# A change to a kernel

A Trainium2 kernel in raw Bass. Each change is traced through the code before it is run; then its result is given, and at the end why.

## The inputs

From the reference program:

~~~python
D_MODEL = 1024
BATCH = 1
SEQ = 1024
DEPTH = 1
PLE_DIM = 256
BLOCK = 128
EPS = 1e-6
ROPE_THETA = 10000.0
RET_HEADS = 4
RET_DK = 128
RET_DV = 128
RET_QKW = RET_HEADS * RET_DK
RET_VW = RET_HEADS * RET_DV
SGU_GROUPS = 4
SGU_GROUP_CH = 128
SGU_WIDTH = SGU_GROUPS * SGU_GROUP_CH
ATT_HEADS = 8
ATT_KV_HEADS = 2
ATT_DH = 64
ATT_GROUP = ATT_HEADS // ATT_KV_HEADS
ATT_QW = ATT_HEADS * ATT_DH
ATT_KVW = ATT_KV_HEADS * ATT_DH
WINDOW = 128
NEG_INF = -1e30
PEER_HEADS = 8
PEER_KEYS = 128
PEER_EXPERTS = PEER_KEYS * PEER_KEYS
PEER_QDIM = 256
PEER_TOPK = 16
IN_WIDTHS = (RET_QKW, RET_QKW, RET_VW, RET_VW,
             SGU_WIDTH, SGU_WIDTH,
             ATT_QW, ATT_KVW, ATT_KVW,
             D_MODEL, D_MODEL, D_MODEL)
D_IN = sum(IN_WIDTHS)
kernel_name = 'hybrid_retention_sgu_swa_peer_encoder'
_drawn_inputs = setup_inputs
def setup_inputs(seed: int = 0) -> dict:
    key = jax.random.key(seed)
    ks = jax.random.split(key, 26)
    nrm = lambda k, shp, sc: jax.random.normal(k, shp, jnp.float32) * sc
    gain = lambda k, shp: 1.0 + 0.05 * jax.random.normal(k, shp, jnp.float32)
    base_decay = jnp.log(2.0 ** (5.0 + jnp.arange(RET_HEADS, dtype=jnp.float32)) - 1.0)
    return {
        'x': nrm(ks[0], (BATCH, SEQ, D_MODEL), 1.0),
        'p': nrm(ks[1], (DEPTH, BATCH, SEQ, PLE_DIM), 1.0),
        'norm_mix': gain(ks[2], (DEPTH, D_MODEL)),
        'w_in': nrm(ks[3], (DEPTH, D_MODEL, D_IN), D_MODEL ** -0.5),
        'ret_decay': base_decay[None, None, :] + nrm(ks[4], (DEPTH, 2, RET_HEADS), 0.1),
        'ret_norm': gain(ks[5], (DEPTH, RET_VW)),
        'sgu_ln_g': gain(ks[6], (DEPTH, SGU_WIDTH)),
        'sgu_ln_b': nrm(ks[7], (DEPTH, SGU_WIDTH), 0.05),
        'sgu_w': nrm(ks[8], (DEPTH, SGU_GROUPS, BLOCK, BLOCK), BLOCK ** -0.5),
        'sgu_b': 1.0 + nrm(ks[9], (DEPTH, SGU_GROUPS, BLOCK), 0.1),
        'att_q_norm': gain(ks[10], (DEPTH, ATT_DH)),
        'att_k_norm': gain(ks[11], (DEPTH, ATT_DH)),
        'att_sink': nrm(ks[12], (DEPTH, ATT_HEADS), 0.5),
        'w_proj_ret': nrm(ks[13], (DEPTH, RET_VW, D_MODEL), RET_VW ** -0.5),
        'w_proj_sgu': nrm(ks[14], (DEPTH, SGU_WIDTH, D_MODEL), SGU_WIDTH ** -0.5),
        'w_proj_att': nrm(ks[15], (DEPTH, ATT_QW, D_MODEL), ATT_QW ** -0.5),
        'w_out': nrm(ks[16], (DEPTH, D_MODEL, D_MODEL), D_MODEL ** -0.5),
        'norm_ffn': gain(ks[17], (DEPTH, D_MODEL)),
        'peer_wq': nrm(ks[18], (DEPTH, D_MODEL, PEER_HEADS * PEER_QDIM), D_MODEL ** -0.5),
        'peer_keys': nrm(ks[19], (DEPTH, PEER_HEADS, 2, PEER_KEYS, PEER_QDIM // 2), (PEER_QDIM // 2) ** -0.5),
        'peer_u': nrm(ks[20], (DEPTH, PEER_EXPERTS, D_MODEL), D_MODEL ** -0.5),
        'peer_v': nrm(ks[21], (DEPTH, PEER_EXPERTS, D_MODEL), PEER_HEADS ** -0.5),
        'norm_ple': gain(ks[22], (DEPTH, D_MODEL)),
        'ple_gate': nrm(ks[23], (DEPTH, D_MODEL, D_MODEL), D_MODEL ** -0.5),
        'ple_proj': nrm(ks[24], (DEPTH, PLE_DIM, D_MODEL), PLE_DIM ** -0.5),
    }
def setup_inputs(seed=0):
    import zlib
    import numpy as np
    out = dict(_drawn_inputs(seed))
    spreads = {}
    factors = {'att_q_norm': 6.827, 'att_k_norm': 6.717, 'att_sink': 8.0, 'norm_ple': 6.931}
    for name, (base, spread) in spreads.items():
        noise = np.random.default_rng([zlib.crc32(name.encode()), seed]).standard_normal(out[name].shape)
        drawn = base * np.exp(spread * noise) if base else spread * noise
        out[name] = __import__('jax').numpy.asarray(drawn.astype(out[name].dtype))
    for name, factor in factors.items():
        out[name] = (out[name] * factor).astype(out[name].dtype)
    return out
~~~

## The kernel

This version passes the check below. Parts that the changes do not touch are left out, as marked.

~~~python
from contextlib import ExitStack
import numpy as np
import concourse.bass as bass
from concourse import mybir
from concourse.alu_op_type import AluOpType as ALU
F32 = mybir.dt.float32
BF16 = mybir.dt.bfloat16
U32 = mybir.dt.uint32
ACT = mybir.ActivationFunctionType
AX = mybir.AxisListType
P = 128
S, D = 1024, 1024
T = S // P
DC = D // P
# ... lines 15 to 19 left out
AH, AKV, AD = 8, 2, 64
AW, AKW = AH * AD, AKV * AD
WIN = 3 * P
NEG = -1e30
PH, PK, PC, TOPK = 8, 128, 128, 16
NSEL = PH * TOPK
CAND = TOPK * TOPK
PLE = 256
HB = 512
KEPT = 3
# ... lines 30 to 36 stand in the diff
    def new(self, nc, name):
        self.taken.append((name, nc.alloc_semaphore(name)))
        return self.taken[-1][1]
    def prime(self, nc):
        for name, semaphore in self.taken:
            if not name.rstrip("0123456789").endswith(("_in", "_step")):
                nc.gpsimd.sem_inc(semaphore, FIRST)
# ... lines 44 to 48 left out
class Order:
    def __init__(self, eng, sem):
        self.eng, self.sem, self.n = eng, sem, 0
    def __call__(self, ins):
        ins.then_inc(self.sem, 1)
        self.n += 1
        self.eng.wait_ge(self.sem, self.n)
    def hold(self):
        self.eng.sem_inc(self.sem, 1)
        self.n += 1
    def turn(self):
        self.hold()
        self.eng.sem_clear(self.sem)
        self.n = 0
def ring(eng, ins, sem, value):
    ins.then_inc(sem, 1)
    eng.wait_ge(sem, value + FIRST)
# ... lines 66 to 69 left out
def matmuls(pe, out, pairs):
    for n, (lhsT, rhs) in enumerate(pairs):
        last = pe.matmul(out, lhsT, rhs, start=(n == 0), stop=(n == len(pairs) - 1))
    return last
# ... lines 74 to 83 left out
class Decays:
    def __init__(self, A, R, sem, sb):
        K = 2 * RH
        self.R, self.K = R, K
        self.Z = {n: sem(n) for n in ("params_in", "lg_ready", "logs_done", "exponents_ready", "exp_done")}
# ... lines 89 to 97 left out
    def loaded(self, eng):
        eng.wait_ge(self.Z["params_in"], 16 * len(self.loads))
# ... lines 100 to 134 left out
def keys_stage(nc, A, R, X):
    NW = 2 * RW + 2 * AKW
    with ExitStack() as ctx:
        sem = lambda n: R["semaphores"].new(nc, "k_" + n)
        sb = lambda n, s: ctx.enter_context(nc.sbuf_tensor("k_" + n, s, F32))
        pb = lambda n, s: ctx.enter_context(nc.psum_tensor("k_" + n, s, F32))
# ... lines 141 to 153 left out
        wk_in, wv_in, wa_in, wp_in, gain_in, x_in, tab_in, pt_in = (sem(n) for n in ("wk_in", "wv_in", "wa_in", "wp_in", "gain_in", "x_in", "tab_in", "pt_in"))
        next_w_in, xnt_out, v_out, kt_out, pp_out = (sem(n) for n in ("next_w_in", "xnt_out", "v_out", "kt_out", "pp_out"))
        Z = {n: sem(n) for n in ("rms_ready square_ready xs_ready xt_done xnt_ready k_done v_done a_done pp_done pp_ready v_ready va_ready k_ready kt_done "
                                 "kt_ready kf_ready kb_ready f_done b_done b_saved f_state ksq_ready kss_ready krms_ready ka_ready kat_done kat_ready "
                                 "eps_ready zeroed dve_step").split()}
        decays = Decays(A, R, sem, sb)
        R["semaphores"].prime(nc)
        block = ctx.enter_context(nc.Block())
        def tiles(eng, tile):
# ... lines 163 to 166 left out
        def _(sp):
            def tile(t, more):
                if more:
                    sp.wait_ge(Z["xs_ready"], t + 1 + FIRST)
                    sp.dma_start(x[:], A["x"][t + 1]).then_inc(x_in, 16)
                sp.wait_ge(Z["xnt_ready"], t + 1 + FIRST)
                sp.dma_start(X["xnt"][t], xnt[:]).then_inc(xnt_out, 16)
                sp.wait_ge(Z["v_ready"], t + 1 + FIRST)
                sp.dma_start(X["v"][t], v[:]).then_inc(v_out, 16)
                sp.wait_ge(Z["pp_ready"], t + 1 + FIRST)
                sp.dma_start(X["pp"][t], pp[:]).then_inc(pp_out, 16)
                if more:
                    sp.dma_start(pt[:], A["p_t"][t + 1]).then_inc(pt_in, 16)
                sp.wait_ge(Z["kt_ready"], t + 1 + FIRST)
                sp.dma_start(X["kt"][t], kt[:]).then_inc(kt_out, 16)
                sp.dma_start(R["w_branches"][:, t, :], A["w_branches_kept"][t]).then_inc(next_w_in, 16)
                if more:
                    sp.wait_ge(Z["ka_ready"], t + 1 + FIRST)
                    sp.dma_start(tab[:], A["rotary"][t + 1]).then_inc(tab_in, 16)
            sp.dma_start(x[:], A["x"][0]).then_inc(x_in, 16)
            decays.load(sp)
            sp.dma_start(w[:, :, 0:RW], A["w_keys"][:, :, 0:RW]).then_inc(wk_in, 16)
            sp.dma_start(w[:, :, RW:2 * RW], A["w_keys"][:, :, RW:2 * RW]).then_inc(wv_in, 16)
            sp.dma_start(tab[:], A["rotary"][0]).then_inc(tab_in, 16)
            sp.dma_start(pt[:], A["p_t"][0]).then_inc(pt_in, 16)
            sp.dma_start(wp[:], A["ple_proj"]).then_inc(wp_in, 16)
            sp.dma_start(w[:, :, 2 * RW:NW], A["w_keys"][:, :, 2 * RW:NW]).then_inc(wa_in, 16)
            sp.dma_start(gain[:], A["att_k_norm"].partition_broadcast(P)).then_inc(gain_in, 16)
# ... lines 195 to 235 left out
        def _(dve):
# ... lines 237 to 288 left out
            dve.wait_ge(gain_in, 16)
            tiles(dve, tile)
        @block.tensor
        def _(pe):
# ... lines 293 to 298 left out
            def tile(t, more):
# ... lines 300 to 309 left out
                for half in range(2):
                    hs = slice(half * HB, (half + 1) * HB)
# ... lines 312 to 328 left out
                for h in range(RH):
                    hs = slice(h * P, (h + 1) * P)
# ... lines 331 to 334 left out
                for h in range(RH):
                    hs = slice(h * P, (h + 1) * P)
# ... lines 337 to 344 left out
def branches_stage(nc, A, R, X):
    Q_A, Q_R, V_S, U_S, G_R = (n * HB for n in range(5))
    with ExitStack() as ctx:
        sem = lambda n: R["semaphores"].new(nc, "b_" + n)
        sb = lambda n, s: ctx.enter_context(nc.sbuf_tensor("b_" + n, s, F32))
        pb = lambda n: ctx.enter_context(nc.psum_tensor("b_" + n, [P, HB], F32))
# ... lines 351 to 368 left out
        par_in, tab_in, kt_in, v_in, mask_in, yt_out = (sem(n) for n in ("par_in", "tab_in", "kt_in", "v_in", "mask_in", "yt_out"))
        xnt_in, w_in, gates_in = sem("xnt_in"), sem("w_in"), sem("gates_in")
# ... lines 371 to 375 left out
        Z = {n: sem(n) for n in names}
# ... lines 377 to 380 left out
        def tiles(eng, tile):
# ... lines 382 to 385 left out
        def _(sp):
            def load(t):
                sp.wait_ge(Z["gr_done"], t + FIRST)
                sp.dma_start(xnt[:], X["xnt"][t].rearrange("p (c n) -> p c n", c=DC)).then_inc(xnt_in, 16)
                sp.wait_ge(Z["qr_ready"], t + FIRST)
                sp.wait_ge(Z["qa_ready"], t + FIRST)
                sp.dma_start(tab[:], A["rotary"][t]).then_inc(tab_in, 16)
                sp.wait_ge(Z["st_done"], t + FIRST)
                sp.dma_start(kt[:], X["kt"][t]).then_inc(kt_in, 16)
                sp.wait_ge(Z["inner_done"], t + FIRST)
                sp.dma_start(v[:], X["v"][t]).then_inc(v_in, 16)
                sp.wait_ge(Z["masked"], t * AH + FIRST)
                sp.dma_start(mask[:], A["window_mask"][t]).then_inc(mask_in, 16)
            def store(t):
# ... lines 400 to 402 left out
                sp.dma_start(X["yt"][t], yt[:]).then_inc(yt_out, 16)
# ... lines 404 to 406 left out
            sp.dma_start(w_last[:], A["w_branches_last"]).then_inc(w_in, 16)
            sp.dma_start(R["ring"][:], A["w_late"][0:2].rearrange("n p c -> p n c")).then_inc(gates_in, 16)
# ... lines 409 to 417 left out
        def _(pe):
            tr = lambda out, x: [pe.transpose(out[:, c * P:(c + 1) * P], x[:, c * P:(c + 1) * P], R["ident"][:]) for c in range(4)][-1]
            def cut(column, out, done):
                late = column // HB >= KEPT
# ... lines 422 to 424 left out
                matmuls(pe, out[:], [(xnt[:, c, :], w(c)) for c in range(DC)]).then_inc(Z[done], 1)
# ... lines 426 to 449 left out
            def scores(t, heads):
                for n in heads:
                    c, half = n // 2, slice(AD * (n % 2), AD * (n % 2) + AD)
                    if n >= 2:
                        pe.wait_ge(Z["masked"], t * AH + n - 1 + FIRST)
                    pe.matmul((p0, p1)[n % 2][:, 0:WIN], qat[half, c * P:(c + 1) * P], win[half, :], start=True, stop=True).then_inc(Z["score_done"], 1)
            def tile(t, before):
# ... lines 457 to 491 left out
                for h in range(RH):
                    hs = slice(h * P, (h + 1) * P)
# ... lines 494 to 507 left out
                for out, done, left, right in ((p5, "inner_done", st, lambda hs: v[:, hs]), (p6, "cross_b_done", qt, lambda hs: R["state_b"][:, t + 1, hs]),
# ... lines 509 to 513 left out
                    for h in range(RH):
                        hs = slice(h * P, (h + 1) * P)
# ... lines 516 to 529 left out
        def _(act):
            def exponentials(t):
                act.wait_ge(Z["max_ready"], t + 1 + FIRST)
                for n in range(AH):
                    ring(act, act.activation(sc[:, n, :], sc[:, n, :], ACT.Exp, bias=att[:, AH + n:AH + n + 1], scale=1.0,
                                             accum_out=att[:, 2 * AH + n:2 * AH + n + 1]), Z["exp_ready"], t * AH + n + 1)
# ... lines 536 to 577 left out
        def _(dve):
# ... lines 579 to 677 left out
            tiles(dve, tile)
            keep_retained(T - 1)
            keep_probs(T - 1, range(AH))
            attended(T - 1)
GROUPS = ((0, 1), (2, 3, 4), (5, 6, 7))
PAIRS = T * NSEL // 2
HEAD_PAIRS = TOPK // 2
RING = 4
# ... lines 686 to 691 stand in the diff
class Job:
    def __init__(self, kind, us, at, n_pa, n_pb, chunk, n_chunks, g=None, i=None, n=None, half=None, j=None, y=None, t=None):
        self.kind, self.us, self.at, self.slot = kind, us, at, None
        self.n_pa, self.n_pb, self.chunk, self.n_chunks = n_pa, n_pb, chunk, n_chunks
        self.pa, self.pb = (), ()
        self.g, self.i, self.n, self.half, self.j, self.y, self.t = g, i, n, half, j, y, t
class Plan:
    def __init__(self):
# ... lines 700 to 709 stand in the diff
        job = Job(kind, us, key, pa, pb, chunk, n_chunks, **at)
        self.jobs.append(job)
        self.of[(kind, *key)] = job
        return job
    def count(self):
        self.jobs.sort(key=lambda job: job.slot)
        self.at = [[] for _ in range(self.n_slots)]
        n_pa = n_pb = 0
        for job in self.jobs:
# ... lines 719 to 723 left out
    def take(self, source, *indices):
        first = len(self.chunks)
        self.chunks += [(source, n) for n in indices]
        return first
    def group(self, g):
        tiles = GROUPS[g]
        k = len(tiles)
        for n in range(UNITS):
            c = self.take("w_late", 3 * n, 3 * n + 1)
            for i in range(k):
                self.add((g, n, i), "gate", 6.9, pa=1, chunk=c, n_chunks=2, g=g, n=n, i=i)
            c = self.take("w_late", 3 * n + 2)
            for i in range(k):
                self.add((g, n, i), "proj", 3.5, pb=1, chunk=c, n_chunks=1, g=g, n=n, i=i)
        for i in range(k):
            self.add((g, i), "turn", 1.8, pb=2, g=g, i=i)
        for half in range(2):
            c = self.take("w_late", 18 + 2 * half, 19 + 2 * half)
            for i in range(k):
                self.add((g, half, i), "out", 6.9, pb=1, chunk=c, n_chunks=2, g=g, half=half, i=i)
        for i in range(k):
            self.add((g, i), "xt", 1.8, pb=2, g=g, i=i)
        y0 = self.n_y
        for y in range(4 * k + 2):
            if y < 4 * k:
                j, i = divmod(y, k)
                if i == 0:
                    c = self.take("w_late", 22 + 2 * j, 23 + 2 * j)
                self.add((g, y), "query", 6.9, pa=1, chunk=c, n_chunks=2, g=g, i=i, j=j, y=y0 + y)
            if 1 <= y <= 4 * k:
                j, i = divmod(y - 1, k)
                self.add((g, y - 1), "qturn", 0.9, pb=1, g=g, i=i, j=j, y=y0 + y - 1)
            if y >= 2:
                j, i = divmod(y - 2, k)
                self.add((g, y - 2), "score", 0.9, pb=1, g=g, i=i, j=j, y=y0 + y - 2)
                self.of["scored", tiles[i], j] = self.jobs[-1]
# ... lines 760 to 766 stand in the diff
                slot, used = slot + 1, 0.0
            if job.kind == "xt":
                slot = max(slot, self.of["out", job.g, 1, job.i].slot + 3)
            job.slot = slot
            used += job.us
            if job is start:
                break
        self.first = slot + 2
        rest = list(jobs)
        us, at = 0.0, float(self.first)
        of_group = [sum(job.us for job in rest if job.g == g) for g in range(len(GROUPS))]
        rate = [PROLOGUE_US] + [0.0] * (len(GROUPS) - 1)
        begin = self.first + of_group[0] / PROLOGUE_US
# ... lines 780 to 799 stand in the diff
        ready = lambda q: self.of["scored", self.order[q][0], self.order[q][1] // 2].slot + 1
        def put(slot, q, part):
            assert slot >= ready(q), (slot, q, ready(q))
            self.parts[slot].append((q, part))
            self.part_slot[q, part] = slot
        for q in range(2):
            for part, after in enumerate((-2, -2, -2, -1)):
                put(self.first + after + q, q, part)
# ... lines 808 to 810 left out
def late_stage(nc, A, R, X):
    plan = Plan()
    with ExitStack() as ctx:
        sem = lambda n: R["semaphores"].new(nc, "l_" + n)
        sb = lambda n, s, d=F32: ctx.enter_context(nc.sbuf_tensor("l_" + n, s, d))
        psum = lambda n, s: ctx.enter_context(nc.psum_tensor("l_" + n, s, F32))
        K = max(len(g) for g in GROUPS)
        rows = sb("rows", [P, SLOTS, 2 * D])
        ring_rest = sb("ring", [P, RING - 2, CHUNK])
# ... lines 820 to 828 stand in the diff
        s_in = sb("s_in", [P, 2, 2, PK])
        hot = sb("hot", [P, TOPK, 2, TOPK])
        top, top_at, top_f = sb("top", [P, 2, TOPK]), sb("top_at", [P, 2, TOPK], U32), sb("top_f", [P, 2, TOPK])
        best, best_at = sb("best", [P, 2, TOPK]), sb("best_at", [P, TOPK], U32)
        part_u, part_f = sb("part_u", [P, 2, TOPK], U32), sb("part_f", [P, 2, TOPK])
        soft, total = sb("soft", [P, 2, TOPK]), sb("total", [P, 2, 3])
        expert, gates = sb("expert", [P, 3, TOPK]), sb("gates", [P, 3, TOPK])
        at = sb("at", [P, 2, TOPK], U32)
        dots, wts = sb("dots", [P, TOPK]), sb("wts", [P, TOPK])
        rms, prms = sb("rms", [P, 3]), sb("prms", [P, 3])
        acc2 = psum("acc2", [P, D])
        pa = [psum(f"pa{n}", [P, HB]) for n in range(2)]
        pb = [psum(f"pb{n}", [P, HB]) for n in range(4)]
# ... lines 842 to 847 left out
        q_of = lambda y: yt[:, (y % 2) * HB:(y % 2 + 1) * HB]
        qt_of = lambda y: yt[:, (2 + y % 2) * HB:(3 + y % 2) * HB]
        so_of = lambda y: yt[:, (4 + y % 2) * HB:(5 + y % 2) * HB]
        chunk = lambda n: R["ring"][:, n % RING, :] if n % RING < 2 else ring_rest[:, n % RING - 2, :]
        wide_chunk = lambda first, c: chunk(first + c // 4).rearrange("p (c n) -> p c n", c=4)[:, c % 4, :]
        nth = lambda g, i: sum(len(group) > i for group in GROUPS[:g + 1])
        n_dve = lambda r: sum(not on_tensor(n) for n in range(r))
        n_pe = lambda r: r - n_dve(r)
        ring_in = [sem(f"ring{n}_in") for n in range(RING)]
# ... lines 857 to 865 stand in the diff
        pa_free, pb_free = [sem(f"pa{n}_free") for n in range(2)], [sem(f"pb{n}_free") for n in range(4)]
        (merged_done, rms_done, rms_ready, xs_ready, prms_done, prms_ready, prstd_ready, out_ready, dve_step, act_step,
         searched, best_ready, parts_ready, converted, neg_ready, exp_ready, sum_ready, gate_ready, chosen, at_ready,
         dot_done, act_done, wts_ready, diag_ready, acc_done, acc2_done, h2_ready, h2t_ready) = (sem(n) for n in (
             "merged_done rms_done rms_ready xs_ready prms_done prms_ready prstd_ready out_ready dve_step act_step "
             "searched best_ready parts_ready converted neg_ready exp_ready sum_ready gate_ready chosen at_ready "
             "dot_done act_done wts_ready diag_ready acc_done acc2_done h2_ready h2t_ready").split())
        block = ctx.enter_context(nc.Block())
        def wait(eng, semaphore, n):
            if n > 0:
                eng.wait_ge(semaphore, n)
# ... lines 877 to 880 left out
        def loaded(eng, n):
            wait(eng, ring_in[n % RING], (n // RING + (n % RING >= 2)) * 16)
# ... lines 883 to 886 left out
        def _(sp):
            def load_chunk(n):
                if n >= RING:
                    before = plan.last_job[n - RING]
                    if before.pa:
                        sp.wait_ge(pa_done, before.pa[-1] + 1)
                    else:
                        sp.wait_ge(pb_done, before.pb[-1] + 1)
                source, at = plan.chunks[n]
                sp.dma_start(chunk(n), A[source][at]).then_inc(ring_in[n % RING], 16)
            def load_group(g):
                if g:
                    k = len(GROUPS[g - 1])
                    sp.wait_ge(pa_done, plan.of["query", g - 1, 4 * k - 1].pa[0] + 1)
                for i, t in enumerate(GROUPS[g]):
                    sp.dma_start(xt[:, i, :], X["xnt"][t]).then_inc(xg_in[i], 16)
# ... lines 903 to 909 left out
            def load_branch(g, n):
                if n > 1:
                    sp.wait_ge(pb_done, plan.of["proj", g, n - 2, len(GROUPS[g]) - 1].pb[0] + 1)
                for i, t in enumerate(GROUPS[g]):
                    sp.dma_start(y_of(n, i), X["yt"][t][:, n % 3 * RW:(n % 3 + 1) * RW]).then_inc(yt_in[n % 2][i], 16)
            def load_x(g):
                for i, t in enumerate(GROUPS[g]):
                    sp.wait_ge(pb_done, plan.of["turn", g, i].pb[-1] + 1)
                    sp.dma_start(merged[:, i, :], A["x"][t]).then_inc(x_in[i], 16)
            def load_keys(g):
                sp.wait_ge(merged_done, sum(len(group) for group in GROUPS[:g + 1]))
                sp.dma_start(keys, A["peer_keys_t"]).then_inc(keys_in, 16)
            def store_normed(g, i):
                sp.wait_ge(xs_ready, sum(len(group) for group in GROUPS[:g]) + i + 1)
                sp.dma_start(X["xn"][GROUPS[g][i]], xt[:, i, :]).then_inc(xn_out[i], 16)
            def load_scores(q):
# ... lines 926 to 928 left out
                wait(sp, searched, q - 1)
                sp.dma_start(s_in[:, q % 2, :, :], X["s"][t][:, h * 2 * PK:(h + 1) * 2 * PK].rearrange("p (a b) -> p a b", a=2)).then_inc(scores_in[q % 2], 16)
            def load_xn(t):
                g = [n for n, group in enumerate(GROUPS) if t in group][0]
                i = GROUPS[g].index(t)
                sp.wait_ge(xn_out[i], nth(g, i) * 16)
                wait(sp, dot_done, (t - 1) * NSEL)
                sp.dma_start(xn[:, t % 2, :], X["xn"][t]).then_inc(xn_in[t % 2], 16)
            def load_h(t):
# ... lines 938 to 951 stand in the diff
                load_chunk(n)
            chunks_at, scores_at, normed_at = ([[] for _ in range(plan.n_slots)] for _ in range(3))
            for g, group in enumerate(GROUPS):
                for i in range(len(group)):
                    normed_at[plan.of["out", g, 1, i].slot + 3].append((g, i))
            for n in range(RING, len(plan.chunks)):
                chunks_at[plan.last_job[n - RING].slot].append(n)
            for q, (t, h) in enumerate(plan.order):
                scores_at[max(plan.part_slot[q - 2, 2] if q > 1 else 0, plan.of["scored", t, h // 2].slot)].append(q)
            for s in range(plan.n_slots):
                for g in range(len(GROUPS)):
                    for n in range(2, UNITS):
                        if s == plan.of["proj", g, n - 2, len(GROUPS[g]) - 1].slot:
                            load_branch(g, n)
                    if s == plan.of["turn", g, len(GROUPS[g]) - 1].slot:
                        load_x(g)
                        load_keys(g)
                    if g and s == plan.of["score", g - 1, 4 * len(GROUPS[g - 1]) - 1].slot:
                        load_group(g)
                for g, i in normed_at[s]:
# ... lines 972 to 979 stand in the diff
                    if s == max(stored, plan.first - 1 if t < 2 else plan.first + (t - 1) * NSEL // 2 + 1):
                        load_xn(t)
                    if s == max(stored, plan.first - 1 if t < 2 else plan.first + (t - 1) * NSEL // 2 + 9):
                        load_h(t)
# ... lines 984 to 993 stand in the diff
        def _(pool):
            def row(r):
                c, n = divmod(r, TOPK)
                if n == 0:
                    pool.wait_ge(chosen, c + 1)
                    pool.tensor_copy(at[:, c % 2, :], expert[:, c % 3, :]).then_inc(at_ready, 1)
                    pool.wait_ge(at_ready, c + 1)
                if r >= SLOTS:
                    if on_tensor(r - SLOTS):
                        pool.wait_ge(acc2_done, n_pe(r - SLOTS) + 1)
                    else:
                        pool.wait_ge(acc_done, n_dve(r - SLOTS) + 1)
                pool.indirect_dma_start(out=rows[:, r % SLOTS, :], out_offset=None, in_=A["peer_uv"],
                                        in_offset=bass.IndirectOffsetOnAxis(ap=at[:, c % 2, n:n + 1], axis=0)).then_inc(row_in[r % SLOTS], 16)
            for r in range(T * NSEL):
                row(r)
            for k in range(SLOTS):
                pool.wait_ge(row_in[k], len(range(k, T * NSEL, SLOTS)) * 16)
        @block.tensor
        def _(pe):
            def into_pa(n):
                wait(pe, pa_free[n % 2], n // 2)
                return pa[n % 2]
            def into_pb(n):
                wait(pe, pb_free[n % 4], n // 4)
                return pb[n % 4]
            def turn8(job, x_c):
                for half in range(2):
                    out = into_pb(job.pb[half])
                    for c in range(4):
                        last = pe.transpose(out[:, c * P:(c + 1) * P], x_c(half * 4 + c), R["ident"][:])
                    last.then_inc(pb_done, 1)
            def gate(job):
# ... lines 1027 to 1031 left out
                matmuls(pe, into_pa(job.pa[0])[:], [(xt[:, job.i, c * P:(c + 1) * P], wide_chunk(job.chunk, c)) for c in range(DC)]).then_inc(pa_done, 1)
            def proj(job):
# ... lines 1034 to 1036 left out
                matmuls(pe, into_pb(job.pb[0])[:], [(y_of(job.n, job.i)[:, c * P:(c + 1) * P], wide_chunk(job.chunk, c)) for c in range(4)]).then_inc(pb_done, 1)
            def turn(job):
                pe.wait_ge(merged_done, sum(len(group) for group in GROUPS[:job.g]) + job.i + 1)
                turn8(job, lambda c: merged[:, job.i, c * P:(c + 1) * P])
            def out(job):
# ... lines 1042 to 1046 left out
                matmuls(pe, into_pb(job.pb[0])[:], [(mt(job.i)[:, c * P:(c + 1) * P], wide_chunk(job.chunk, c)) for c in range(DC)]).then_inc(pb_done, 1)
            def turn_normed(job):
                pe.wait_ge(xs_ready, sum(len(group) for group in GROUPS[:job.g]) + job.i + 1)
                turn8(job, lambda c: xt[:, job.i, c * P:(c + 1) * P])
            def query(job):
# ... lines 1052 to 1056 left out
                matmuls(pe, into_pa(job.pa[0])[:], [(xt[:, job.i, c * P:(c + 1) * P], wide_chunk(job.chunk, c)) for c in range(DC)]).then_inc(pa_done, 1)
# ... lines 1058 to 1062 left out
                last.then_inc(pb_done, 1)
            def score(job):
                pe.wait_ge(keys_in, 16 * (job.g + 1))
                freed_pb(pe, qturn_of[job.y].pb[0])
                o = into_pb(job.pb[0])
                for c in range(4):
                    last = pe.matmul(o[:, c * P:(c + 1) * P], qt_of(job.y)[:, c * P:(c + 1) * P], keys[:, job.j * 4 + c, :], start=True, stop=True)
# ... lines 1070 to 1083 stand in the diff
                if first:
                    wait(pe, h2_ready, r // NSEL)
                for half in range(2):
                    hs = slice(half * HB, (half + 1) * HB)
                    ins = pe.matmul(acc2[:, hs], diag[n_pe(r) % DIAGS][:], rows[:, r % SLOTS, D + half * HB:D + (half + 1) * HB], start=first, stop=last)
                ins.then_inc(acc2_done, 1)
            query_of = {job.y: job for job in plan.jobs if job.kind == "query"}
            qturn_of = {job.y: job for job in plan.jobs if job.kind == "qturn"}
            programs = {"gate": gate, "proj": proj, "turn": turn, "out": out, "xt": turn_normed, "query": query, "qturn": turn_query, "score": score,
# ... lines 1093 to 1102 left out
        def _(act):
            order = Order(act, act_step)
            def sigmoid_gate(job):
                act.wait_ge(pa_done, job.pa[0] + 1)
                if job.n:
                    freed_pb(act, plan.of["proj", job.g, job.n - 1, job.i].pb[0])
                act.activation(sg(job.i), pa[job.pa[0] % 2][:], ACT.Sigmoid).then_inc(pa_free[job.pa[0] % 2], 1)
            def keep_merged(job):
                for half in range(2):
                    n = job.pb[half]
                    act.wait_ge(pb_done, n + 1)
                    act.copy(mt(job.i)[:, half * HB:(half + 1) * HB], pb[n % 4][:]).then_inc(pb_free[n % 4], 1)
            def norm(g, i):
                k = sum(len(group) for group in GROUPS[:g]) + i
                freed_pb(act, plan.of["out", g, 1, i].pb[0])
                wait(act, rms_ready, k)
                act.activation(xt[:, i, :], merged[:, i, :], ACT.Square, accum_out=rms[:, 0:1]).then_inc(rms_done, 1)
                act.dma_start(X["h"][GROUPS[g][i]], merged[:, i, :]).then_inc(h_out[i], 16)
                act.wait_ge(rms_done, k + 1)
                wait(act, xs_ready, k)
                act.activation(rms[:, 1:2], rms[:, 0:1], ACT.Sqrt, scale=1.0 / D, bias=R["eps"][:]).then_inc(rms_ready, 1)
            def keep_normed(job):
                g, i = job.g, job.i
                act.wait_ge(xn_out[i], nth(g, i) * 16)
                for half in range(2):
# ... lines 1128 to 1131 left out
                    act.copy(xt[:, i, half * HB:(half + 1) * HB], pb[n % 4][:]).then_inc(pb_free[n % 4], 1)
            def keep_query(job):
                n = job.pa[0]
                act.wait_ge(pa_done, n + 1)
                if job.y > 1:
                    act.wait_ge(pb_done, qturn_of[job.y - 2].pb[0] + 1)
                act.copy(q_of(job.y), pa[n % 2][:]).then_inc(pa_free[n % 2], 1)
# ... lines 1139 to 1142 left out
            def keep_scores(job):
                n, y = job.pb[0], job.y
                act.wait_ge(pb_done, n + 1)
                wait(act, s_out[y % 2], y // 2 * 16)
                act.copy(so_of(y), pb[n % 4][:]).then_inc(pb_free[n % 4], 1)
                freed_pb(act, n)
                act.dma_start(X["s"][GROUPS[job.g][job.i]][:, job.j * HB:(job.j + 1) * HB], so_of(y)).then_inc(s_out[y % 2], 16)
            def norm_sum(job):
                t = job.t
# ... lines 1152 to 1158 stand in the diff
            def keep_sum(job):
                norm_sum(job)
                act.wait_ge(prms_ready, job.t + 1)
                for half in range(2):
                    n = job.pb[half]
                    act.wait_ge(pb_done, n + 1)
                    for c in range(4):
                        col = half * 4 + c
                        ins = act.mul(ht[:, col * P:(col + 1) * P], pb[n % 4][:, c * P:(c + 1) * P], R["col_ple"][:, col:col + 1])
                    ins.then_inc(pb_free[n % 4], 1)
            def sigmoid_sum(job):
                n = job.pa[0]
                act.wait_ge(prstd_ready, job.t + 1)
                act.wait_ge(pa_done, n + 1)
                wait(act, out_ready, job.t)
                act.activation(o[:, job.half * HB:(job.half + 1) * HB], pa[n % 2][:], ACT.Sigmoid, scale=prms[:, 2:3]).then_inc(pa_free[n % 2], 1)
# ... lines 1175 to 1179 left out
            def exponentials(q):
# ... lines 1181 to 1183 left out
                act.activation(soft[:, q % 2, :], best[:, q % 2, :], ACT.Exp, bias=total[:, q % 2, 0:1], scale=1.0, accum_out=total[:, q % 2, 1:2]).then_inc(exp_ready, 1)
# ... lines 1185 to 1189 left out
            def weights(g):
# ... lines 1191 to 1195 left out
                for r in (2 * g, 2 * g + 1) if on_tensor(2 * g) else (2 * g + 1, 2 * g):
                    m = r % TOPK
                    ins = act.mul(wts[:, m:m + 1], dots[:, m:m + 1], gates[:, c % 3, m:m + 1])
                    if on_tensor(r):
                        order(ins)
                        wait(act, acc2_done, n_pe(r) - DIAGS + 1)
                        act.mul(diag[n_pe(r) % DIAGS][:], R["ident"][:], wts[:, m:m + 1]).then_inc(diag_ready, 1)
# ... lines 1203 to 1227 left out
            for i in range(K):
                act.wait_ge(h_out[i], nth(len(GROUPS) - 1, i) * 16)
        @block.vector
        def _(dve):
# ... lines 1232 to 1238 left out
            def merge(job):
                half, br = divmod(job.n, 3)
# ... lines 1241 to 1244 left out
                if br == 0:
                    wait(dve, h_out[job.i], (nth(job.g, job.i) - 1) * 16)
                    evacuate(n, tt(m, pb[n % 4][:], sg(job.i), ALU.mult))
                else:
                    evacuate(n, tt(part_sum, pb[n % 4][:], sg(job.i), ALU.mult))
                    ins = tt(m, m, part_sum, ALU.add)
                    if job.n == UNITS - 1:
                        ins.then_inc(merged_done, 1)
                        dve.wait_ge(merged_done, sum(len(group) for group in GROUPS[:job.g]) + job.i + 1)
# ... lines 1254 to 1261 left out
            def scale(g, i):
# ... lines 1263 to 1265 left out
                dve.wait_ge(gain_in, 16)
                dve.scalar_tensor_tensor(out=xt[:, i, :], in0=merged[:, i, :], scalar=rms[:, 2:3], in1=gain[:], op0=ALU.mult, op1=ALU.mult).then_inc(xs_ready, 1)
                dve.wait_ge(xs_ready, k + 1)
            def reciprocal_rms(job):
                dve.wait_ge(prms_ready, job.t + 1)
                if job.t:
                    freed_pa(dve, plan.of["pgate", job.t - 1, 1].pa[0])
                dve.reciprocal(prms[:, 2:3], prms[:, 1:2]).then_inc(prstd_ready, 1)
                dve.wait_ge(prstd_ready, job.t + 1)
            def output(t):
                for half in range(2):
# ... lines 1277 to 1283 stand in the diff
                    eight = slice(8 * k, 8 * k + 8)
                    order(dve.max(values[:, eight], scores))
                    order(dve.max_index(where[:, eight], values[:, eight], scores))
                    if k == 0:
                        order(dve.match_replace(out=scores, in_to_replace=values[:, eight], in_values=scores, imm_value=-3e38))
            def search_keys(q, half):
                dve.wait_ge(scores_in[q % 2], (q // 2 + 1) * 16)
                wait(dve, converted, q)
                top16(s_in[:, q % 2, half, :], top[:, half, :], top_at[:, half, :])
            def search_pairs(q):
                tt(grid(cand[:]), top[:, 0, :].unsqueeze(2).to_broadcast(square), top[:, 1, :].unsqueeze(1).to_broadcast(square), ALU.add).then_inc(searched, 1)
                dve.wait_ge(searched, q + 1)
                wait(dve, gate_ready, q - 1)
# ... lines 1297 to 1301 left out
            def choose(q):
                dve.wait_ge(converted, q + 1)
                wait(dve, at_ready, q - 2)
# ... lines 1305 to 1313 left out
            def dot(r):
                t, n = r // NSEL, r % TOPK
                if r % NSEL == 0:
                    dve.wait_ge(xn_in[t % 2], (t // 2 + 1) * 16)
                dve.wait_ge(row_in[r % SLOTS], (r // SLOTS + 1) * 16)
                u = rows[:, r % SLOTS, 0:D]
                dve.scalar_tensor_tensor(out=u, in0=u, scalar=1.0, in1=xn[:, t % 2, :], op0=ALU.mult, op1=ALU.mult,
                                         accum_out=dots[:, n:n + 1]).then_inc(dot_done, 1)
            def weigh(r):
                t, n = r // NSEL, r % TOPK
# ... lines 1324 to 1336 stand in the diff
            for g, group in enumerate(GROUPS):
                for i in range(len(group)):
                    scales_at[plan.of["out", g, 1, i].slot + 3].append((g, i))
            for s in range(plan.n_slots):
                order.turn()
                for g, i in scales_at[s]:
                    scale(g, i)
                for job in plan.at[s - 1] if s else ():
# ... lines 1345 to 1364 left out
SPILLS = {"xnt": [T, P, DC * P], "v": [T, P, RW], "kt": [T, P, RW], "yt": [T, P, 3 * RW], "pp": [T, P, D], "h": [T, P, D], "xn": [T, P, D],
          "s": [T, P, 2 * PH * PK]}
def build_program(nc, A, X=None):
    if X is None:
        X = {n: nc.dram_tensor(f"kept_{n}", s, F32).ap() for n, s in SPILLS.items()}
    with ExitStack() as ctx:
# ... lines 1371 to 1373 left out
        R["ring"] = ctx.enter_context(nc.sbuf_tensor("all_ring", [P, 2, CHUNK], F32))
# ... lines 1375 to 1383 left out
def constants():
# ... lines 1385 to 1401 left out
    return {"rotary": table, "window_mask": mask, "distance": distance, "exponent_col": exponents, "ident": np.eye(P, dtype=np.float32),
            "iota16": np.tile(np.arange(TOPK, dtype=np.float32), (P, 1))}
def layout(x, p, norm_mix, w_in, ret_decay, ret_norm, sgu_ln_g, sgu_ln_b, sgu_w, sgu_b, att_q_norm, att_k_norm, att_sink, w_proj_ret, w_proj_sgu,
           w_proj_att, w_out, norm_ffn, peer_wq, peer_keys, peer_u, peer_v, norm_ple, ple_gate, ple_proj):
    c = np.ascontiguousarray
    chunks = lambda w: c(np.asarray(w).reshape(-1, P, w.shape[-1]).transpose(1, 0, 2))
# ... lines 1408 to 1413 left out
    q_a = np.concatenate([q_a[:, s] for s in by_head], axis=1)
    wpa = np.concatenate([np.asarray(w_proj_att[0])[s] for s in by_head], axis=0)
    def quarters(w):
        w = np.asarray(w).reshape(-1, 4, P, HB).transpose(0, 2, 1, 3)
        return [part.reshape(P, CHUNK) for part in w]
    late = []
    for n in range(UNITS):
        half, br = divmod(n, 3)
# ... lines 1422 to 1428 stand in the diff
        "x": c(np.asarray(x[0]).reshape(T, P, D)),
# ... lines 1430 to 1436 stand in the diff
        "norm_mix_col": col(norm_mix[0]), "ret_norm_col": col(ret_norm[0]), "norm_ple_col": col(norm_ple[0]), "norm_ffn": np.asarray(norm_ffn[0]),
        "ret_decay": np.asarray(ret_decay[0]).reshape(2 * RH), "att_sink": np.asarray(att_sink[0])[heads],
        "att_q_norm": np.asarray(att_q_norm[0]), "att_k_norm": np.asarray(att_k_norm[0]),
        "sgu_ln_g": np.asarray(sgu_ln_g[0]), "sgu_ln_b": np.asarray(sgu_ln_b[0]),
        "sgu_w_t": c(np.asarray(sgu_w[0]).transpose(2, 0, 1)), "sgu_b_col": c(np.asarray(sgu_b[0]).T),
    }
    return {n: c(a) for n, a in (arrays | constants()).items()}
def kernel(**inputs):
# ... lines 1445 to 1448 left out
    A = {n: nc.dram_tensor(f"in_{n}", a.shape, mybir.dt.from_np(a.dtype), kind="ExternalInput").ap() for n, a in arrays.items()}
    A["out"] = nc.dram_tensor("out", (T, P, D), F32, kind="ExternalOutput").ap()
# ... lines 1451 to 1453 left out
~~~

## The check

Each version is built for the chip and then run in the instruction-level simulator with its race detector on. The run must end, and the outputs must be finite and agree with the reference within bounds. A version can fail by a data race, a semaphore race, a deadlock, NaN or inf, wrong values, a read of memory that it has not written, or a refusal by the build. The simulator fills memory that was never written with NaN and refuses most reads of bytes that still belong to an earlier tile.

## Change 1, to the kernel above

~~~diff
--- before.py
+++ after.py
@@ -30,7 +30,7 @@
 NR = 4 * (RD // 2)
 NA = 2 * (AD // 2)
 FIRST = 1
-SLOTS = 6
+SLOTS = 11
 class Semaphores:
     def __init__(self):
         self.taken = []
@@ -686,6 +686,8 @@
 CHUNK = 2048
 UNITS = 6
 DIAGS = 3
+ACCS = 3
+PLE_TILES = ((0, 1), (2, 3, 4, 5, 6, 7))
 PROLOGUE_US = 6.5
 def on_tensor(r):
     return r % 2 == 1 or r % 8 == 6
@@ -700,10 +702,12 @@
         self.jobs, self.chunks, self.last_job = [], [], {}
         self.n_y = 0
         self.of = {}
-        for g in range(len(GROUPS)):
-            self.group(g)
+        self.group(0)
+        self.group(1)
+        self.ple(PLE_TILES[0])
+        self.group(2)
+        self.ple(PLE_TILES[1])
         self.place()
-        self.ple()
         self.count()
         self.searches()
     def add(self, key, kind, us, pa=0, pb=0, chunk=None, n_chunks=0, **at):
@@ -760,7 +764,7 @@
         self.n_y += 4 * k
     def place(self):
         slot, used = 0, 0.0
-        jobs = iter(self.jobs)
+        jobs = iter([job for job in self.jobs if job.t is None])
         start = self.of["score", 0, 1]
         for job in jobs:
             if used >= PROLOGUE_US or job.kind == "xt":
@@ -780,20 +784,32 @@
         for g in range(1, len(GROUPS)):
             end = self.first + GROUPS[g][0] * NSEL // 2 - 2 * HEAD_PAIRS - 8
             rate[g] = of_group[g] / (end - begin)
-            begin = end
+            begin = self.first + len(PLE_TILES[0]) * NSEL // 2 + 6
         for job in rest:
+            if job.g == 2:
+                at = max(at, float(begin))
             if job.kind == "xt":
                 at = max(at, self.of["out", job.g, 1, job.i].slot + 3.0)
             job.slot = int(at)
             at += job.us / rate[job.g]
         self.end = self.first + PAIRS
         self.n_slots = self.end + 10
-    def ple(self):
+        self.place_ple()
+    def ple(self, tiles):
+        c = self.take("w_late", 30, 31, 32, 33)
+        for t in tiles:
+            self.add((t,), "hturn", 1.8, pb=2, t=t)
+            for half in range(2):
+                self.add((t, half), "pgate", 6.9, pa=1, chunk=c + 2 * half, n_chunks=2, t=t, half=half)
+    def place_ple(self):
+        free = 0
         for t in range(T):
-            slot = self.first + (t + 1) * NSEL // 2
-            for after, job in ((1, self.add((t,), "hturn", 1.8, pb=2, t=t)), (3, self.add((t, 0), "pgate", 6.9, pa=1, t=t, half=0)),
-                               (4, self.add((t, 1), "pgate", 6.9, pa=1, t=t, half=1))):
-                job.slot = slot + after
+            queries = [job.slot for job in self.jobs if job.kind == "query" and job.g <= (t not in PLE_TILES[0]) + 1]
+            slot = max(self.first + (t + 1) * NSEL // 2, max(queries) + 4, free)
+            self.of["hturn", t].slot = slot + 1
+            for half in range(2):
+                self.of["pgate", t, half].slot = slot + 3 + half
+            free = slot + 6
     def searches(self):
         self.order = [(t, h) for t in range(T) for h in range(PH)]
         self.parts, self.part_slot = [[] for _ in range(self.n_slots)], {}
@@ -820,9 +836,8 @@
         xt = sb("xt", [P, K, D])
         yt = sb("yt", [P, 2 * K * RW])
         merged = sb("merged", [P, K, D])
-        wg = sb("wg", [P, DC, D])
         ht, o = sb("ht", [P, D]), sb("o", [P, D])
-        xn, acc = sb("xn", [P, 2, D]), sb("acc", [P, 2, D])
+        xn, acc = sb("xn", [P, 2, D]), sb("acc", [P, ACCS, D])
         sgk = sb("sgk", [P, 2 * PH * PK])
         gain = sb("gain", [P, D])
         diag = [sb(f"diag{n}", [P, P]) for n in range(DIAGS)]
@@ -857,9 +872,9 @@
         xg_in, x_in = ([sem(f"{n}{i}_in") for i in range(K)] for n in ("xg", "x"))
         yt_in = [[sem(f"yt{n}_{i}_in") for i in range(K)] for n in range(2)]
         h_out, xn_out = [sem(f"h{i}_out") for i in range(K)], [sem(f"xn{i}_out") for i in range(K)]
-        keys_in, gain_in, wg_in = sem("keys_in"), sem("gain_in"), sem("wg_in")
+        keys_in, gain_in = sem("keys_in"), sem("gain_in")
         s_out, scores_in = [sem(f"s{n}_out") for n in range(2)], [sem(f"scores{n}_in") for n in range(2)]
-        xn_in, acc_in = [sem(f"xn{n}_in") for n in range(2)], [sem(f"acc{n}_in") for n in range(2)]
+        xn_in, acc_in = [sem(f"xn{n}_in") for n in range(2)], [sem(f"acc{n}_in") for n in range(ACCS)]
         row_in = [sem(f"row{n}_in") for n in range(SLOTS)]
         pp_in, out_done = sem("pp_in"), sem("out_done")
         pa_done, pb_done = sem("pa_done"), sem("pb_done")
@@ -938,14 +953,14 @@
                 g = [n for n, group in enumerate(GROUPS) if t in group][0]
                 i = GROUPS[g].index(t)
                 sp.wait_ge(h_out[i], nth(g, i) * 16)
-                wait(sp, out_done, (t - 1) * 16)
-                sp.dma_start(acc[:, t % 2, :], X["h"][t]).then_inc(acc_in[t % 2], 16)
+                wait(sp, out_done, (t - ACCS + 1) * 16)
+                sp.dma_start(acc[:, t % ACCS, :], X["h"][t]).then_inc(acc_in[t % ACCS], 16)
             def load_pp(t):
                 sp.wait_ge(pa_done, plan.of["pgate", t, 1].pa[0] + 1)
                 sp.dma_start(ht[:], X["pp"][t]).then_inc(pp_in, 16)
             def store_tile(t):
                 sp.wait_ge(out_ready, t + 1)
-                sp.dma_start(A["out"][t], acc[:, t % 2, :]).then_inc(out_done, 16)
+                sp.dma_start(A["out"][t], acc[:, t % ACCS, :]).then_inc(out_done, 16)
             load_group(0)
             sp.dma_start(gain[:], A["norm_ffn"].partition_broadcast(P)).then_inc(gain_in, 16)
             for n in range(2, RING):
@@ -972,8 +987,6 @@
                     store_normed(g, i)
                 for q in scores_at[s]:
                     load_scores(q)
-                if s == 8:
-                    sp.dma_start(wg[:], A["ple_gate"]).then_inc(wg_in, 16)
                 for t in range(T):
                     g = [n for n, group in enumerate(GROUPS) if t in group][0]
                     stored = plan.of["out", g, 1, GROUPS[g].index(t)].slot + 5
@@ -984,10 +997,9 @@
                 for n in chunks_at[s]:
                     load_chunk(n)
                 for t in range(T):
-                    after = s - plan.first - (t + 1) * NSEL // 2
-                    if after == 4:
+                    if s == plan.of["pgate", t, 1].slot:
                         load_pp(t)
-                    if after == 7:
+                    if s == plan.of["pgate", t, 1].slot + 3:
                         store_tile(t)
             sp.wait_ge(out_done, T * 16)
         @block.gpsimd
@@ -1070,14 +1082,13 @@
                 last.then_inc(pb_done, 1)
             def turn_sum(job):
                 pe.wait_ge(h2_ready, job.t + 1)
-                turn8(job, lambda c: acc[:, job.t % 2, c * P:(c + 1) * P])
+                turn8(job, lambda c: acc[:, job.t % ACCS, c * P:(c + 1) * P])
             def gate_product(job):
-                if job.t == 0:
-                    pe.wait_ge(wg_in, 16)
+                loaded(pe, job.chunk)
+                loaded(pe, job.chunk + 1)
                 for n in plan.of["hturn", job.t].pb:
                     freed_pb(pe, n)
-                hs = slice(job.half * HB, (job.half + 1) * HB)
-                matmuls(pe, into_pa(job.pa[0])[:], [(ht[:, c * P:(c + 1) * P], wg[:, c, hs]) for c in range(DC)]).then_inc(pa_done, 1)
+                matmuls(pe, into_pa(job.pa[0])[:], [(ht[:, c * P:(c + 1) * P], wide_chunk(job.chunk, c)) for c in range(DC)]).then_inc(pa_done, 1)
             def weigh(r):
                 first, last = n_pe(r) == n_pe(r // NSEL * NSEL), n_pe(r) + 1 == n_pe((r // NSEL + 1) * NSEL)
                 pe.wait_ge(diag_ready, n_pe(r) + 1)
@@ -1152,7 +1163,7 @@
                 act.wait_ge(h2_ready, t + 1)
                 wait(act, out_ready, t)
                 wait(act, prms_ready, t)
-                act.activation(ht[:], acc[:, t % 2, :], ACT.Square, accum_out=prms[:, 0:1]).then_inc(prms_done, 1)
+                act.activation(ht[:], acc[:, t % ACCS, :], ACT.Square, accum_out=prms[:, 0:1]).then_inc(prms_done, 1)
                 act.wait_ge(prms_done, t + 1)
                 wait(act, prstd_ready, t)
                 act.activation(prms[:, 1:2], prms[:, 0:1], ACT.Sqrt, scale=1.0 / D, bias=R["eps"][:]).then_inc(prms_ready, 1)
@@ -1277,7 +1288,7 @@
                     freed_pa(dve, plan.of["pgate", t, half].pa[0])
                 dve.wait_ge(pp_in, (t + 1) * 16)
                 order(tt(o[:], o[:], ht[:], ALU.mult))
-                tt(acc[:, t % 2, :], acc[:, t % 2, :], o[:], ALU.add).then_inc(out_ready, 1)
+                tt(acc[:, t % ACCS, :], acc[:, t % ACCS, :], o[:], ALU.add).then_inc(out_ready, 1)
                 dve.wait_ge(out_ready, t + 1)
             def top16(scores, values, where):
                 for k in range(2):
@@ -1324,13 +1335,13 @@
                 dve.wait_ge(wts_ready, n_dve(r) + 1)
                 wait(dve, acc_done, n_dve(r))
                 if r % NSEL == 0:
-                    dve.wait_ge(acc_in[t % 2], (t // 2 + 1) * 16)
-                dve.scalar_tensor_tensor(out=acc[:, t % 2, :], in0=rows[:, r % SLOTS, D:2 * D], scalar=wts[:, n:n + 1], in1=acc[:, t % 2, :],
+                    dve.wait_ge(acc_in[t % ACCS], (t // ACCS + 1) * 16)
+                dve.scalar_tensor_tensor(out=acc[:, t % ACCS, :], in0=rows[:, r % SLOTS, D:2 * D], scalar=wts[:, n:n + 1], in1=acc[:, t % ACCS, :],
                                          op0=ALU.mult, op1=ALU.add).then_inc(acc_done, 1)
             def finish(t):
                 dve.wait_ge(acc_done, n_dve((t + 1) * NSEL))
                 dve.wait_ge(acc2_done, n_pe((t + 1) * NSEL))
-                tt(acc[:, t % 2, :], acc[:, t % 2, :], acc2[:], ALU.add).then_inc(h2_ready, 1)
+                tt(acc[:, t % ACCS, :], acc[:, t % ACCS, :], acc2[:], ALU.add).then_inc(h2_ready, 1)
                 dve.wait_ge(h2_ready, t + 1)
             programs = {"proj": merge, "out": add_input, "hturn": reciprocal_rms}
             scales_at = [[] for _ in range(plan.n_slots)]
@@ -1422,7 +1433,7 @@
         cols = slice(half * HB, (half + 1) * HB)
         late += quarters((g0, g1, g2)[br][:, cols])
         late += quarters((np.asarray(w_proj_ret[0]), np.asarray(w_proj_sgu[0]), wpa)[br][:, cols])
-    for w_square in (np.asarray(w_out[0]), np.asarray(peer_wq[0])):
+    for w_square in (np.asarray(w_out[0]), np.asarray(peer_wq[0]), np.asarray(ple_gate[0])):
         for column in range(0, w_square.shape[1], HB):
             late += quarters(w_square[:, column:column + HB])
     arrays = {
@@ -1430,7 +1441,7 @@
         "p_t": c(np.asarray(p[0, 0]).reshape(T, P, 2, P).transpose(0, 3, 2, 1)),
         "w_keys": chunks(np.concatenate([k_r, v_r, k_a, v_a], axis=1)),
         "w_branches_kept": c(np.concatenate([q_a, q_r, v_s], axis=1).reshape(DC, P, KEPT * HB)), "w_branches_last": chunks(np.concatenate([u_s, g_r], axis=1)),
-        "w_late": np.stack(late), "ple_gate": chunks(ple_gate[0]),
+        "w_late": np.stack(late),
         "ple_proj": chunks(ple_proj[0]),
         "peer_keys_t": c(np.asarray(peer_keys[0]).reshape(2 * PH, PK, PC).transpose(2, 0, 1)),
         "peer_uv": np.concatenate([peer_u[0], peer_v[0]], axis=1),
~~~

### Trace

1. The diff, hunk by hunk.
- SLOTS 6→11: `rows` has 11 slots and `row_in` 11 semaphores.
- ACCS = 3 and PLE_TILES are new.
- Plan.__init__: group 0, group 1, ple (0,1), group 2, ple (2..7), then place.
- place(): filters on `job.t is None`; a new `begin` for group 2; calls place_ple.
- ple(): takes four ring chunks 30..33 of `w_late` per call. place_ple() sets the slots of hturn and pgate.
- SBUF: `wg` goes, `acc` becomes [P, 3, D].
- Semaphores: `wg_in` goes, `acc_in` has three.
- SP: load_h waits on `out_done` for tile t-3; load_pp and store_tile are tied to pgate slots; the `wg` load goes.
- PE: `gate_product` takes ring chunks; acc is indexed by t % ACCS.
- ACT and DVE: the same acc index, with acc_in counts by t // ACCS.
- layout: ple_gate is appended to `late` and the separate array goes.

2. Space, since `rows` grows by 5·8192 = 40960 bytes, `acc` by 4096 and `wg` frees 32768.
- In bytes per partition: rows 90112, ring_rest 16384, xt, yt and merged 36864 (RW = 512), ht and o 8192, xn 8192, acc 12288, sgk 8192, gain 4096, diag 1536, s_in and hot 4096, small tiles about 1648. Sum 191600.
- With R["ring"] 16384 and ident 512 it is 208496. The Trainium skill's SBUF page gives about 208 KiB usable, 212992 bytes.
- The rest of R is in lines left out. The printed sum fits with about 4.4 KB to spare, so nothing printed refuses it.

3. Are the new chunk indices right? `late` has 18 chunks from the units, 4 from w_out (18..21) and 8 from peer_wq (22..29), so ple_gate is 30..33. quarters gives two chunks per half, and pgate uses `c + 2 * half` with `n_chunks=2`; `wide_chunk(job.chunk, c)` for c 0..7 covers those two chunks. The weights are the right ones, and `loaded` waits for both.

4. Slots of group 1, writing F for plan.first. For g = 1, `end` = F + 2·64 − 16 − 8 = F+104. After that iteration `begin = self.first + len(PLE_TILES[0]) * NSEL // 2 + 6` = F+134. For t = 0, place_ple admits queries with g ≤ 1, the last of them near F+100, so slot is about F+104: hturn F+105, pgate about F+107 and F+108. For t = 1, slot is max(F+128, ...) = F+128: hturn F+129, pgate F+131 and F+132.

5. Does ring order hold where group 2 follows the first ple? Group 2's first chunk needs the slot of ple's first chunk, last used by pgate (1,0) at F+131. Group 2 starts at max(at, F+134). The load comes after the use and before the need, so this order is consistent.

6. Slots of group 2. `end` = F + 5·64 − 24 = F+296, so its work is spread over 162 slots from F+134. Its total is 6·3·10.4 = 187.2, turn 5.4, out 41.4, xt 5.4, and 12·8.7 = 104.4 for queries, 343.8 in all; the rate is about 2.12 per slot. The last query has 6.9 + 4.5 of work from its start to the end, so it sits near F+290.

7. place_ple for t = 2: `(t not in PLE_TILES[0]) + 1` is 2, so queries of all groups count. slot = max(F+192, about F+290+4, free) ≈ F+294. So hturn 2 is at about F+295, pgate (2,0) at F+297 and pgate (2,1) at F+298. Tile 2's sum is finished near F+192, but its gate is delayed by about a hundred slots, because the ring holds group 2's weights until then.

8. Where does SP store tile 2? `if s == plan.of["pgate", t, 1].slot + 3: store_tile(t)` puts it at about F+301. Only `store_tile` increments `out_done` in the printed lines: `sp.dma_start(A["out"][t], acc[:, t % ACCS, :]).then_inc(out_done, 16)`.

9. Does three-deep acc cover that delay? load_h(t) runs at `max(stored, plan.first + (t - 1) * NSEL // 2 + 9)` and first waits `wait(sp, out_done, (t - ACCS + 1) * 16)`.
- t = 3: slot F+137, needs 16, tile 0 stored at about F+111. Order good.
- t = 4: slot F+201, needs 32, tile 1 stored at F+135. Order good.
- t = 5: 4·64 + 9 gives F+265. `stored` is the slot of out (2,1,0) plus 5; 213.3 of work lies before its end, so its slot is at most about F+234 and stored about F+239. Hence F+265. It needs (5−2)·16 = 48.

10. Value 48 takes the stores of tiles 0, 1 and 2. The third is emitted on SP at about F+301, some 36 slots after the wait at F+265 on the same queue. SP's program is a Python-unrolled in-order stream, `for s in range(plan.n_slots)`, so SP stops at `out_done >= 48` with only 32 reached, and the store that would raise it is behind the wait. No other engine can raise it.

11. Could a slot estimate be off enough to escape? The store is at the last query's slot + 4 + 4 + 3. It would have to come before F+265, meaning a last group 2 query before F+254. The rate spreads group 2 to F+296 by construction, so its last query cannot be that early. Rounding moves it by a slot or so only.

12. What happens after the stop: SP no longer loads chunks, scores or xn. PE starves in group 2 for its next ring chunk, and tile 5's scores and normalised rows never arrive. All engines end waiting.

13. Other places, briefly. acc_in counts: tile 5 would be the second load of acc slot 2, and `(5 // 3 + 1) * 16` = 32 is right. rows with 11 slots: pool waits for `r - SLOTS` through on_tensor, and row_in counts use r // SLOTS, both symbolic. The slots at which DVE calls output(t) are in lines left out; with SP stopped they cannot help.

14. Weighing. The SP self-wait at load_h(5) is met on every schedule, because wait and increment are in one queue in the wrong order. No race or wrong index shows before it; the space total is narrow but fits in what is printed. The forecast is a hang: SP waits for out_done 48 ahead of its own store of tile 2.

Verdict before the run: it deadlocks (chance of passing: 4 in 100).

### Result

The version deadlocked.

~~~text
DeadlockException: Deadlock detected!
simulate(): machine quiescent with 5 timeline(s) still parked — deadlock:
  Core 0: SP waits for an instruction of its own.
  The program has branches, so an instruction said to be still to come may never run.
  Core 0: SP is stuck at I-2444 (DMACopy, kernel.py:957): l_out_done (Sem145) is 32 and must be >= 48. SP I-2475 (DMACopy, kernel.py:963) would add 16, but comes 18 instructions after this wait, on the same engine; 5 more instructions would add to it.
  Core 0: ACT is stuck at I-14609 (EventSemaphore, just before kernel.py:1149): l_pa_done (Sem146) is 81 and must be >= 82. PE I-9849 (Matmult, kernel.py:72) would add 1, but comes 9 instructions after I-9840, where PE is stuck; 14 more instructions would add to it.
  Core 0: PE is stuck at I-9840 (EventSemaphore, just before kernel.py:72): l_ring0_in (Sem100) is 352 and must be >= 368. SP I-2446 (DMACopy, kernel.py:911) would add 16, but comes 1 instruction after I-2444, where SP is stuck; 1 more instruction would add to it.
  Core 0: DVE is stuck at I-21944 (EventSemaphore, just before kernel.py:1296): l_scores1_in (Sem127) is 288 and must be >= 304. SP I-2451 (DMACopy, kernel.py:945) would add 16, but comes 4 instructions after I-2444, where SP is stuck; 13 more instructions would add to it.
  Core 0: PL is stuck at I-4983 (RegisterMove, just before kernel.py:1018): l_acc2_done (Sem179) is 352 and must be >= 353. PE I-9852 (Matmult, kernel.py:1099) would add 1, but comes 11 instructions after I-9840, where PE is stuck; 287 more instructions would add to it.
~~~

## Trying a fix

Step 10 found it: SP I-2444 waits for l_out_done 48 while it reads 32, and SP's own I-2475 comes 18 instructions later. `load_h` needs a slot after the store. Each store is also made to wait for the earlier ones.

~~~diff
--- before.py
+++ after.py
@@ -960,4 +960,5 @@
                 sp.dma_start(ht[:], X["pp"][t]).then_inc(pp_in, 16)
             def store_tile(t):
+                wait(sp, out_done, t * 16)
                 sp.wait_ge(out_ready, t + 1)
                 sp.dma_start(A["out"][t], acc[:, t % ACCS, :]).then_inc(out_done, 16)
@@ -993,5 +994,6 @@
                     if s == max(stored, plan.first - 1 if t < 2 else plan.first + (t - 1) * NSEL // 2 + 1):
                         load_xn(t)
-                    if s == max(stored, plan.first - 1 if t < 2 else plan.first + (t - 1) * NSEL // 2 + 9):
+                    freed = plan.of["pgate", t - ACCS, 1].slot + 4 if t >= ACCS else 0
+                    if s == max(stored, freed, plan.first - 1 if t < 2 else plan.first + (t - 1) * NSEL // 2 + 9):
                         load_h(t)
                 for n in chunks_at[s]:
~~~

Tile 5's load moves to about F+302, one slot after tile 2's store and before its sums near F+320. The other loads keep their slots. Each store now waits for all earlier stores, so store 1 cannot stand in for store 0 at `load_h(3)`. No space or count changes. The remaining risk is a second fault in the delayed gates of tiles 2 and 3 or in left-out lines; a pass is likelier than not. Chance of passing: 77 in 100.

The patched version passed the check.

The run confirms that the order on SP is closed; the patched version was not run on a chip. The later `freed` slot cures it. The added `wait` in `store_tile` answers no fault reported by any message.

## Why change 1 failed

Rule, from code and message: a wait must not precede, on its own queue, the increment that it needs. In the kernel before the change, tile t-2 was stored at F + (t-1)·64 + 7, two slots before `load_h(t)` at + 9, with F for `plan.first`.

A chip would hang too: the Trainium skill's DMA page says that a semaphore wait is held on the issuing sequencer before dispatch, and SP would never pass it. Chip not run.

The trace in hindsight. Steps 7 to 10 decided it.

Step 9 is false in "213.3 of work lies before its end": 187.2 + 5.4 + 20.7 = 213.3 lies before its start, and 220.2 before its end. The slot F+234 still stands.

Step 9 checked at `load_h(3)` only that tile 0's store is issued first.

Step 12 is false in "normalised rows never arrive": `load_xn(5)` is issued at F+257, ahead of the stuck `load_h(5)`. The scores that DVE misses first are tile 4's: 304 means q = 37.

The build went through, so step 2's doubt over the unseen rest of R is settled. The patched version passed with the unseen calls of `output(t)` as they were, so step 13's open point hid no second fault.

To carry over. When a change moves a store or a wait on its semaphore in a statically unrolled queue, or changes the count waited for, recompute for every tile the slots of both and check that every store which the wait counts comes first. Check too that each store which it does not count is ordered after the wait or after the stores that it counts.
